# A change to a kernel

A Trainium2 kernel in Tile for eight cores. Each change is traced through the code before it is run; then its result is given, and at the end why.

## The inputs

From the reference program:

~~~python
D_MODEL = 1024
BATCH = 1
SEQ = 512
DEPTH = 1
DEC_BATCH = 1
DEC_SEQ = 256
PAST_LEN = 128
N_META = 16
MLA_HEADS = 8
QK_NOPE = 64
QK_ROPE = 32
V_HEAD = 64
Q_LORA = 384
KV_LORA = 256
ROPE_THETA = 10000.0
Q_BLOCK = 128
GDN_HEADS = 8
GDN_DK = 64
GDN_DV = 64
CONV_K = 4
CHUNK = 64
MLA_W = MLA_HEADS * V_HEAD
GDN_W = GDN_HEADS * GDN_DV
MIX_W = MLA_W + GDN_W
QKV_W = GDN_HEADS * (2 * GDN_DK + GDN_DV)
D_FF = 4 * D_MODEL
IN_SPLITS = (Q_LORA, KV_LORA, QK_ROPE, QKV_W, GDN_W, GDN_HEADS, GDN_HEADS, GDN_HEADS, GDN_HEADS)
N_IN = Q_LORA + KV_LORA + QK_ROPE + QKV_W + GDN_W + 4 * GDN_HEADS
DN_ALPHA = (2 * DEPTH) ** 0.25
DN_BETA = (8 * DEPTH) ** -0.25
LN_EPS = 1e-5
RMS_EPS = 1e-6
kernel_name = 'hymba_mla_bigdn_deepnorm_encoder'
_drawn_inputs = setup_float32
def setup_float32(seed: int = 0) -> dict:
    key = jax.random.key(0)
    ks = jax.random.split(key, 32)
    f32 = jnp.float32
    def nrm(i, shape, scale):
        return jax.random.normal(ks[i], shape, f32) * scale
    def gain(i, shape):
        return 1.0 + 0.02 * jax.random.normal(ks[i], shape, f32)
    def dt_bias(i):
        dt = jnp.exp(jax.random.uniform(ks[i], (DEPTH, GDN_HEADS), f32, np.log(1e-3), np.log(1e-1)))
        return dt + jnp.log(-jnp.expm1(-dt))
    return {
        'x_prompt': nrm(0, (BATCH, SEQ, D_MODEL), 1.0),
        'x_sample': nrm(1, (DEC_BATCH, DEC_SEQ, D_MODEL), 1.0),
        'meta_tokens': nrm(2, (N_META, D_MODEL), 1.0),
        'ln_in_g': gain(3, (D_MODEL,)),
        'ln_in_b': nrm(4, (D_MODEL,), 0.02),
        'w_in': nrm(5, (DEPTH, D_MODEL, N_IN), D_MODEL ** -0.5),
        'g_cq': gain(6, (DEPTH, Q_LORA)),
        'g_ckv': gain(7, (DEPTH, KV_LORA)),
        'w_uq': nrm(8, (DEPTH, Q_LORA, MLA_HEADS * (QK_NOPE + QK_ROPE)), Q_LORA ** -0.5),
        'w_uk': nrm(9, (DEPTH, KV_LORA, MLA_HEADS * QK_NOPE), KV_LORA ** -0.5),
        'w_uv': nrm(10, (DEPTH, KV_LORA, MLA_HEADS * V_HEAD), KV_LORA ** -0.5),
        'conv_w': nrm(11, (DEPTH, CONV_K, QKV_W), CONV_K ** -0.5),
        'a_log_f': jnp.log(jax.random.uniform(ks[12], (DEPTH, GDN_HEADS), f32, 1.0, 16.0)),
        'a_log_b': jnp.log(jax.random.uniform(ks[13], (DEPTH, GDN_HEADS), f32, 1.0, 16.0)),
        'dt_bias_f': dt_bias(14),
        'dt_bias_b': dt_bias(15),
        'gdn_norm_g': gain(16, (DEPTH, GDN_DV)),
        'w_out': nrm(17, (DEPTH, MIX_W, D_MODEL), MIX_W ** -0.5 * DN_BETA),
        'ln1_g': gain(18, (DEPTH, D_MODEL)),
        'ln1_b': nrm(19, (DEPTH, D_MODEL), 0.02),
        'w_ff1': nrm(20, (DEPTH, D_MODEL, D_FF), D_MODEL ** -0.5),
        'w_ff2': nrm(21, (DEPTH, D_FF, D_MODEL), D_FF ** -0.5 * DN_BETA),
        'ln2_g': gain(22, (DEPTH, D_MODEL)),
        'ln2_b': nrm(23, (DEPTH, D_MODEL), 0.02),
    }
def setup_float32(seed=0):
    import zlib
    import numpy as np
    out = dict(_drawn_inputs(seed))
    spreads = {}
    factors = {'ln_in_g': 2.747,
     'g_cq': 8.0,
     'g_ckv': 8.0,
     'a_log_b': 2.977,
     'gdn_norm_g': 8.0,
     'ln1_g': 2.772,
     'ln1_b': 2.706,
     'ln2_g': 2.819,
     'ln2_b': 2.909}
    for name, (base, spread) in spreads.items():
        noise = np.random.default_rng([zlib.crc32(name.encode()), seed]).standard_normal(out[name].shape)
        drawn = base * np.exp(spread * noise) if base else spread * noise
        out[name] = __import__('jax').numpy.asarray(drawn.astype(out[name].dtype))
    for name, factor in factors.items():
        out[name] = (out[name] * factor).astype(out[name].dtype)
    return out
def setup_inputs():
    return {k: jnp.asarray(v).astype(jnp.bfloat16) for k, v in setup_float32(0).items()}
~~~

## The kernel

This version passes the check below. Parts that the changes do not touch are left out, as marked.

~~~python
import numpy as np
import ml_dtypes
from contextlib import ExitStack
import concourse.bass as bass
from concourse import mybir
from concourse.kernels.custom_comms.mesh import tile_mesh_allgather_device, tile_mesh_alltoall_device
ALL = ("core_a", "core_b", "hbm")
G = [list(range(8))]
AF = mybir.ActivationFunctionType
OP = mybir.AluOpType
BF = mybir.dt.bfloat16
FH = mybir.dt.float16
F32 = mybir.dt.float32
ALPHA = 2.0 ** 0.25
def input_shard_spec():
    return {
        "x_prompt": (None, ALL, None),
        "x_sample": (None, ALL, None),
        "meta_tokens": (ALL, None),
        "w_uq": (None, None, ALL),
        "w_uk": (None, None, ALL),
        "w_uv": (None, None, ALL),
    }
# ... lines 24 to 51 left out
    def pack(d, dt):
        offs, cols, o = {}, [], 0
        for k, v in d.items():
            v = np.asarray(v, np.float32)
            sh = v.shape[1:]
            n = int(np.prod(sh))
            offs[k] = (o, sh)
            cols.append(v.reshape(128, n))
            o += n
        return np.concatenate(cols, 1).astype(dt), offs
# ... lines 62 to 66 left out
    own = np.zeros((8, 100, 64), np.float32)
# ... lines 68 to 78 left out
def kernel(tc, ins, outs):
    nc = tc.nc
    (cf_np, cf_o), (cb_np, cb_o) = _consts()
    own_np, qt_np = _rope_np()
    cf_d = nc.inline_tensor(cf_np, name="cf_const")
    cb_d = nc.inline_tensor(cb_np, name="cb_const")
    own_d = nc.inline_tensor(own_np, name="ropeown_const")
    qt_d = nc.inline_tensor((qt_np * 96.0 ** -0.5).astype(np.float32), name="ropeq_const")
    act = nc.scalar.activation
    V = nc.vector
    P_ = nc.gpsimd
    mm = nc.tensor.matmul
    with ExitStack() as es:
        sb = es.enter_context(tc.sbuf_pool(name="sb", bufs=1))
        ps = es.enter_context(tc.psum_pool(name="ps", bufs=1))
        gs = ExitStack()
        gp = gs.enter_context(tc.sbuf_pool(name="gp", bufs=1))
        def K(shape, dt, name, tag=None):
            return sb.tile(shape, dt, name=name, tag=tag or name)
        def T(shape, dt, name, tag=None):
            return gp.tile(shape, dt, name=name, tag=tag or name)
        NB = {"mm": 3, "tr": 2, "ml": 1, "oo": 1}
        def PS(shape, dt=F32, tag="mm"):
            return ps.tile(shape, dt, name="p_" + tag, tag=tag, bufs=NB[tag])
        nc.scalar.preload_act_table_set("natural_log_exp_and_others")
        x = T([100, 1024], BF, "x")
        nc.sync.dma_start(out=x[0:64, :], in_=ins["x_prompt"][0])
        nc.scalar.dma_start(out=x[64:96, :], in_=ins["x_sample"][0])
        nc.sync.dma_start(out=x[96:98, :], in_=ins["meta_tokens"][:, :])
        nc.scalar.dma_start(out=x[98:100, :], in_=ins["meta_tokens"][:, :])
        cb = K([128, cb_np.shape[1]], BF, "cb")
        nc.sync.dma_start(out=cb[:], in_=cb_d[:, :])
        def view(tile_, o):
            off, sh = o
            n = int(np.prod(sh))
            a = tile_[:, off:off + n]
            return a.rearrange("p (a b) -> p a b", a=sh[0]) if len(sh) == 2 else a
        B = {k: view(cb, o) for k, o in cb_o.items()}
        ident = B["ident"]
        vecs = K([37, 128], BF, "vecs")
        for name, r0, n in (("ln_in_g", 0, 8), ("ln_in_b", 8, 8)):
            nc.scalar.dma_start(out=vecs[r0:r0 + n, :], in_=ins[name].rearrange("(k p) -> k p", p=128))
        for name, r0, n in (("g_cq", 32, 3), ("g_ckv", 35, 2), ("ln1_g", 16, 8), ("ln1_b", 24, 8)):
            nc.sync.dma_start(out=vecs[r0:r0 + n, :], in_=ins[name][0].rearrange("(k p) -> k p", p=128))
        pid = nc.sync.partition_id()
        w_in = ins["w_in"][0]
        wv = w_in.rearrange("(k p) n -> p k n", p=128)
        wl = K([128, 8, 704], BF, "wl", "slA")
        nc.sync.dma_start(out=wl[:, :, 0:384], in_=wv[:, :, 0:384])
        nc.sync.dma_start(out=wl[:, :, 384:416], in_=wv[:, :, 2720:2752])
        nc.sync.dma_start(out=wl[:, :, 416:448], in_=wv[:, :, 640:672])
        nc.sync.dma_start(out=wl[:, :, 448:704], in_=wv[:, :, 384:640])
        gb = T([100, 16], BF, "gb")
        ga = T([100, 16], BF, "ga")
        for d, nm in enumerate("fb"):
            nc.scalar.dma_start(out=gb[:, 8 * d:8 * d + 8], in_=ins["dt_bias_" + nm][0:1, :].broadcast_to([100, 8]))
            nc.scalar.dma_start(out=ga[:, 8 * d:8 * d + 8], in_=ins["a_log_" + nm][0:1, :].broadcast_to([100, 8]))
        own = T([100, 64], F32, "own")
        nc.sync.dma_start(out=own[:], in_=own_d[bass.ds(pid * 100, 100), :])
        wh = T([128, 8, 256], BF, "wh")
        for j in range(4):
            nc.sync.dma_start(out=wh[:, :, 64 * j:64 * j + 64], in_=wv[:, :, bass.ds(672 + 512 * j + pid * 64, 64)])
        cw = T([4, 3, 64], BF, "cw")
        for j in range(3):
            nc.sync.dma_start(out=cw[:, j, :], in_=ins["conv_w"][0][:, bass.ds(512 * j + pid * 64, 64)])
        cf = T([128, cf_np.shape[1]], F32, "cf")
        nc.sync.dma_start(out=cf[:], in_=cf_d[:, :])
        Fc = {k: view(cf, o) for k, o in cf_o.items()}
        gng = T([64, 1], BF, "gng")
        nc.sync.dma_start(out=gng[:], in_=ins["gdn_norm_g"][0].rearrange("(p o) -> p o", o=1))
        wuq = T([128, 3, 128], BF, "wuq")
        wqv = ins["w_uq"][0].rearrange("(k p) n -> p k n", p=128)
        nc.sync.dma_start(out=wuq[:, :, 0:96], in_=wqv)
        nc.sync.dma_start(out=wuq[:, :, 96:112], in_=wqv[:, :, 80:96])
        nc.sync.dma_start(out=wuq[:, :, 112:128], in_=wqv[:, :, 64:80])
        wuk = T([128, 2, 64], BF, "wuk")
        nc.sync.dma_start(out=wuk[:], in_=ins["w_uk"][0].rearrange("(k p) n -> p k n", p=128))
        wuv = T([128, 2, 64], BF, "wuv")
        nc.sync.dma_start(out=wuv[:], in_=ins["w_uv"][0].rearrange("(k p) n -> p k n", p=128))
        rq = T([128, 768], F32, "rq")
        nc.sync.dma_start(out=rq[64:128, :], in_=qt_d[:, :])
        identh_t = K([128, 128], FH, "identh")
        V.tensor_copy(identh_t[:], ident)
        identh = identh_t[:]
        eps = K([128, 4], F32, "eps")
        V.memset(eps[:, 0:1], 1e-5)
        V.memset(eps[:, 1:2], 1e-6)
        V.memset(eps[0:64, 2:3], float(np.log(0.125)))
        V.memset(eps[64:128, 2:3], 0.0)
        V.memset(eps[:, 3:4], 1.0)
        def ln_rs(st, n, tag):
            mv = K([128, 2], F32, "mv" + tag)
            V.bn_aggr(mv[0:n, :], st[0:n, :, :].rearrange("p a b -> p (a b)"))
            rs = K([128, 2], F32, "rs" + tag)
            act(rs[0:n, 0:1], mv[0:n, 1:2], AF.Ln, bias=eps[0:n, 0:1])
            act(rs[0:n, 1:2], rs[0:n, 0:1], AF.Exp, scale=-0.5)
            return mv, rs
        st0 = K([128, 2, 6], F32, "st0")
        for i in range(2):
            V.bn_stats(st0[0:100, i, :], x[:, 512 * i:512 * i + 512])
        mv, rs = ln_rs(st0, 100, "0")
        xn = K([100, 1024], FH, "xn")
        for i in range(2):
            V.tensor_scalar(xn[:, 512 * i:512 * i + 512], x[:, 512 * i:512 * i + 512], mv[0:100, 0:1], rs[0:100, 1:2], OP.subtract, OP.mult)
        pv = PS([128, 128], BF, "oo")
        nc.tensor.transpose(pv[:, 0:37], vecs[:], ident[0:37, 0:37])
        vc = K([128, 37], F32, "vc")
        V.tensor_copy(vc[:], pv[:, 0:37])
        hT = T([128, 2, 4, 100], FH, "hT")
        hG = K([128, 2, 8, 4, 100], FH, "hG", "slB")
        with tc.collective(replica_groups=G, shared_outs=[hG[:]], sems=2) as cc:
            incs = []
            for hh in range(2):
                pt = PS([128, 4, 128], FH, "tr")
                for k in range(4):
                    kk = 4 * hh + k
                    nc.tensor.transpose(pt[:, k, 0:100], xn[:, 128 * kk:128 * kk + 128], identh[0:100, 0:100])
                for k in range(4):
                    kk = 4 * hh + k
                    if hh:
                        act(hT[:, hh, k, :], pt[:, k, 0:100], AF.Identity, scale=vc[:, kk:kk + 1], bias=vc[:, 8 + kk:9 + kk])
                    else:
                        V.tensor_scalar(hT[:, hh, k, :], pt[:, k, 0:100], vc[:, kk:kk + 1], vc[:, 8 + kk:9 + kk], OP.mult, OP.add)
                incs.append(cc.remote_dma_broadcast_einops(hG[:, hh], hT[:, hh], remote_sem=cc.sems[hh], repeat="R p k t -> S p R k t"))
            for hh in range(2):
                cc.wait_inc(cc.sems[hh], 16, acquire=[hG[:, hh]])
        pl1 = PS([128, 512])
        pl2 = PS([128, 512])
        for k in range(8):
            mm(pl1[0:100, 0:448], hT[:, k // 4, k % 4, :], wl[:, k, 0:448], start=k == 0, stop=k == 7)
        for k in range(8):
            mm(pl2[0:100, 0:256], hT[:, k // 4, k % 4, :], wl[:, k, 448:704], start=k == 0, stop=k == 7)
        lat = T([100, 6, 128], FH, "lat")
        ss = T([100, 4], F32, "ss")
        junk = T([100, 384], F32, "junk", "zr")
        Z = T([100, 32], F32, "Z")
        az = T([100, 32], F32, "az")
        C = T([100, 32], F32, "C")
        kr = T([100, 32], F32, "kr")
        kr2 = T([100, 32], F32, "kr2")
        act(C[:, 0:16], ga[:], AF.Exp)
        P_.tensor_scalar(C[:, 0:16], C[:, 0:16], -1.0 / 16, 1.0, OP.mult, OP.mult)
        V.memset(C[:, 16:32], -1.0)
        V.tensor_tensor(Z[:, 0:16], pl1[0:100, 384:400], gb[:], OP.add)
        V.tensor_scalar_mul(Z[:, 16:32], pl1[0:100, 400:416], -1.0)
        V.tensor_copy(kr[:], pl1[0:100, 416:448])
        act(junk[:, 0:384], pl1[0:100, 0:384], AF.Square, accum_out=ss[:, 0:1])
        act(junk[:, 0:256], pl2[0:100, 0:256], AF.Square, accum_out=ss[:, 1:2])
        act(ss[:, 2:3], ss[:, 0:1], AF.Ln, scale=1.0 / 384, bias=eps[0:100, 1:2])
        act(ss[:, 3:4], ss[:, 1:2], AF.Ln, scale=1.0 / 256, bias=eps[0:100, 1:2])
        act(ss[:, 2:4], ss[:, 2:4], AF.Exp, scale=-0.5)
        act(az[:], Z[:], AF.Abs)
        act(az[:], az[:], AF.Exp, scale=-1.0)
        act(az[:], az[:], AF.Ln, bias=eps[0:100, 3:4])
        nc.scalar.preload_act_table_set("silu_and_others")
        P_.tensor_tensor(kr2[:, 0:16], kr[:, 16:32], own[:, 32:48], OP.mult)
        P_.tensor_tensor(kr2[:, 16:32], kr[:, 0:16], own[:, 48:64], OP.mult)
        P_.tensor_tensor(kr[:], kr[:], own[:, 0:32], OP.mult)
        for j in range(2):
            P_.tensor_tensor(lat[:, 5, 64 + 32 * j:96 + 32 * j], kr[:], kr2[:], OP.add)
        latf = lat[:].rearrange("p a b -> p (a b)")
        V.tensor_scalar_mul(latf[:, 0:384], pl1[0:100, 0:384], ss[:, 2:3])
        V.tensor_scalar_mul(latf[:, 384:640], pl2[0:100, 0:256], ss[:, 3:4])
        V.scalar_tensor_tensor(az[:], Z[:], 0.0, az[:], OP.max, OP.add)
        V.tensor_tensor(az[:], az[:], C[:], OP.mult)
        V.tensor_scalar_max(az[:], az[:], -60000.0)
        V.tensor_copy(lat[:, 5, 0:32], az[:])
        V.tensor_tensor(lat[:, 5, 32:64], az[:], lat[:, 5, 0:32], OP.subtract)
        latT = T([128, 6, 100], FH, "latT")
        for hh in range(2):
            pt = PS([128, 4, 128], FH, "tr")
            for k in range(3):
                kk = 3 * hh + k
                nc.tensor.transpose(pt[:, k, 0:100], lat[:, kk, :], identh[0:100, 0:100])
            for k in range(3):
                kk = 3 * hh + k
                if hh == 0:
                    act(latT[:, kk, :], pt[:, k, 0:100], AF.Copy, scale=vc[:, 32 + kk:33 + kk])
                elif kk < 5:
                    V.tensor_scalar_mul(latT[:, kk, :], pt[:, k, 0:100], vc[:, 32 + kk:33 + kk])
                else:
                    V.tensor_copy(latT[:, kk, :], pt[:, k, 0:100])
        latG = K([128, 8, 6, 100], FH, "latG", "slC")
        tile_mesh_allgather_device(tc, latG[:], latT[:], "R p k t -> S p R k t", replica_groups=G)
        pcw = PS([128, 2, 4], BF, "oo")
        nc.tensor.transpose(pcw[:, 0, :], cw[:, 0:2, :].rearrange("p a b -> p (a b)"), ident[0:4, 0:4])
        nc.tensor.transpose(pcw[0:64, 1, :], cw[:, 2, :], ident[0:4, 0:4])
        cwT = T([128, 2, 4], F32, "cwT")
# ... lines 267 to 275 left out
        for j in range(4):
            V.tensor_copy(sel[:, j:j + 1], ident[:, bass.ds(8 * j + pidv, 1)])
            V.tensor_copy(sel2[:, j:j + 1], ident[:, bass.ds(32 + 8 * j + pidv, 1)])
        V.tensor_tensor(sel[:], sel[:], sel2[:], OP.add)
        xc = T([128, 2, 806], BF, "xc")
        V.memset(xc[:], 0.0)
        zg = T([64, 768], BF, "zg")
        zr = T([64, 768], F32, "zr")
        for m in (1, 0):
            pA = PS([128, 512])
            pB = PS([128, 512])
            for k in range(8):
                h_ = hG[:, k // 4, :, k % 4, :]
                lw = wh[:, k, 128 * m:128 * m + 128]
                mm(pA[:], lw, h_[:, :, 0:64], start=k == 0, stop=k == 7)
                mm(pB[:, 0:256], lw, h_[:, :, 64:96], start=k == 0, stop=k == 7, skip_group_check=True)
                mm(pB[:, 256:288], lw, h_[:, :, 96:100].rearrange("p r (s t) -> p s r t", s=2), start=False, stop=k == 7, skip_group_check=True)
            n = 128 if m == 0 else 64
            if m == 0:
                act(xc[0:n, m, 17:529], pA[0:n, :], AF.Copy)
# ... lines 296 to 300 left out
            if m == 1:
                act(zr[:, 0:512], pA[64:128, :], AF.Silu)
                act(zr[:, 512:768], pB[64:128, 0:256], AF.Silu)
# ... lines 304 to 321 left out
        rk = T([128, 800], BF, "rk")
        lnr = T([128, 800], F32, "lnr")
        kq = T([64, 2, 800], BF, "kq")
        for c0, c1 in ((0, 512), (512, 800)):
            V.tensor_tensor(sq[:, c0:c1], yqk[:, c0:c1], yqk[:, c0:c1], OP.mult)
        for c0, c1 in ((0, 512), (512, 800)):
            pn = PS([128, 512])
            mm(pn[:, 0:c1 - c0], B["bones"], sq[:, c0:c1], start=True, stop=True)
            act(lnr[:, c0:c1], pn[:, 0:c1 - c0], AF.Ln, bias=eps[:, 1:2])
            act(rk[:, c0:c1], lnr[:, c0:c1], AF.Exp, scale=-0.5, bias=eps[:, 2:3])
            V.tensor_tensor(kq[:, 0, c0:c1], yqk[64:128, c0:c1], rk[64:128, c0:c1], OP.mult)
            V.tensor_tensor(kq[:, 1, c0:c1], yqk[0:64, c0:c1], rk[0:64, c0:c1], OP.mult)
        kt = T([128, 7, 192], BF, "kt")
# ... lines 335 to 347 left out
        lc = T([128, 3, 800], FH, "lc")
        def lccopy(j, e):
            e(lc[:, j, 0:512].rearrange("p (r t) -> p r t", r=8), latG[:, :, 3 + j, 0:64])
            e(lc[:, j, 512:768].rearrange("p (r t) -> p r t", r=8), latG[:, :, 3 + j, 64:96])
            e(lc[:, j, 768:800].rearrange("p (s r t) -> p s r t", s=2, r=8), latG[:, :, 3 + j, 96:100].rearrange("p r (s t) -> p s r t", s=2))
# ... lines 353 to 355 left out
        wo = K([128, 8, 1024], BF, "wo")
        wf1 = []
        for j in range(8):
            wf1.append(K([128, 8, 512], BF, "wf1_%d" % j, {0: "slA", 1: "slB", 2: "slC"}.get(j)))
        for t in [wo] + wf1[3:]:
            P_.memset(t[0:1, 0, 0:2], 0.0)
        wov = ins["w_out"][0].rearrange("(b h p) n -> b p h n", b=2, p=64)
        wf1v = ins["w_ff1"][0].rearrange("(k p) n -> p k n", p=128)
        for j in (0, 1):
            nc.sync.dma_start(out=wf1[j][:], in_=wf1v[:, :, 512 * j:512 * j + 512])
        nc.sync.dma_start(out=wo[64:128, :, :], in_=wov[0])
        nc.sync.dma_start(out=wo[0:64, :, :], in_=wov[1])
        for j in (3, 4, 5, 6, 7, 2):
            nc.sync.dma_start(out=wf1[j][:], in_=wf1v[:, :, 512 * j:512 * j + 512])
        mixS = K([128, 8, 96], BF, "mixS")
        mixG = K([128, 8, 96], BF, "mixG")
        def mixv(rows, seq):
            return mixS[rows, :, 0:64] if seq == 0 else mixS[rows, :, 64:96]
        def mla():
# ... lines 375 to 377 left out
            for which, c0, n in (("P", 0, 512), ("S", 512, 256)):
                pq = PS([128, 512], F32, "ml")
                for k in range(3):
                    src = latG[:, :, k, 0:64] if which == "P" else latG[:, :, k, 64:96]
# ... lines 382 to 404 left out
            for seq, c0, nk, qts in ((0, 0, 512, 4), (1, 512, 256, 2)):
# ... lines 406 to 419 left out
                for kt_ in range(qts + 1):
# ... lines 421 to 425 left out
                    PT = T([128, 4, 128], FH, "PT", "PT%d" % (kt_ % 2))
# ... lines 427 to 435 left out
        def gdn():
# ... lines 437 to 445 left out
            GL = T([128, 6, 2, 132], F32, "GL")[:, :, :, 0:128]
# ... lines 447 to 474 left out
            AT = T([64, 6, 2, 64], BF, "AT")
            QeT = T([64, 6, 2, 128], BF, "QeT", "lnr")
            GR = [(g, 128, 4) for g in range(3)] + [(3, 32, 1)]
            st = [dict() for _ in GR]
            def W(tag, g, shape):
                return T(shape, BF, "w%s%d" % (tag, g))
            def f4(a):
                return a.rearrange("p (c d) t -> p c d t", d=2)
            def mask(nm_, g, P):
                if g == 3:
                    return B[nm_][0:32, 0:1, 0:32]
                return B[nm_].unsqueeze(1).to_broadcast([128, 2, 2, 128])
            def m4(a, g):
                return a if g == 3 else f4(a)
            def expand(out, src, P, nm, e=V):
                e.tensor_tensor(out.rearrange("p m (b j) -> p m b j", j=16),
                                src.unsqueeze(2).to_broadcast([P, nm, P // 16, 16]),
                                B["blk16"][0:P, 0:P].rearrange("p (b j) -> p b j", j=16).unsqueeze(1).to_broadcast([P, nm, P // 16, 16]),
                                OP.mult)
# ... lines 494 to 540 left out
            yield
            def scale(out, in_, s_, d):
                P_.tensor_tensor(out[:, :, d, :], in_, s_.unsqueeze(2).to_broadcast([128, 6, 64]), OP.mult)
            for d in range(2):
# ... lines 545 to 687 left out
            S = {(0, 0): Sm[:, 0, :], (4, 0): Sm[:, 2, :]}
# ... lines 689 to 734 left out
        tile_mesh_alltoall_device(tc, mixG[:], mixS[:], replica_groups=G)
        gs.close()
        gp = es.enter_context(tc.sbuf_pool(name="tail", bufs=1, reuse_waits="tile"))
        def bcast_row(ap, name):
            t = T([96, 1024], BF, name)
            nc.scalar.dma_start(out=t[:], in_=ap.rearrange("(o f) -> o f", o=1).broadcast_to([96, 1024]))
            return t
# ... lines 742 to 747 left out
        for t in wf2:
            P_.memset(t[0:1, 0, 0:2], 0.0)
# ... lines 750 to 754 left out
        g2 = bcast_row(ins["ln2_g"][0], "g2")
        b2 = bcast_row(ins["ln2_b"][0], "b2")
        r1 = T([96, 1024], F32, "r1")
        st1 = K([128, 2, 6], F32, "st1")
        for hh in range(2):
# ... lines 760 to 765 left out
        mv, rs = ln_rs(st1, 96, "1")
        xn1 = T([96, 1024], BF, "xn1")
        h1T = T([128, 8, 96], BF, "h1T")
        for hh in range(2):
# ... lines 770 to 784 left out
        hid = T([128, 32, 96], BF, "hid")
# ... lines 786 to 793 left out
        r2 = T([96, 1024], F32, "r2", "r1")
        st2 = K([128, 2, 6], F32, "st2")
        for hh in range(2):
# ... lines 797 to 802 left out
        mv, rs = ln_rs(st2, 96, "2")
        yo = T([96, 2, 512], BF, "yo")
        yG = K([96, 2, 8, 512], BF, "yG", "wo")
        t2 = T([96, 1024], F32, "t2", "hres")
        with tc.collective(replica_groups=G, shared_outs=[yG[:]], sems=2) as cc:
            for hh in range(2):
                cs = slice(512 * hh, 512 * hh + 512)
                V.tensor_scalar(t2[:, cs], r2[:, cs], mv[0:96, 0:1], rs[0:96, 1:2], OP.subtract, OP.mult)
                V.tensor_tensor(t2[:, cs], t2[:, cs], g2[:, cs], OP.mult)
                V.tensor_tensor(yo[:, hh, :], t2[:, cs], b2[:, cs], OP.add)
                cc.remote_dma_broadcast_einops(yG[:, hh], yo[:, hh], remote_sem=cc.sems[hh], repeat="R p f -> S p R f")
            for hh in range(2):
                cc.wait_inc(cc.sems[hh], 16, acquire=[yG[:, hh]])
        for hh in range(2):
# ... lines 817 to 820 left out
~~~

## The check

Each version is built for the chip and then run in the instruction-level simulator with its race detector on. The run must end, and the outputs must be finite and agree with the reference within bounds. A version can fail by a data race, a semaphore race, a deadlock, NaN or inf, wrong values, a read of memory that it has not written, or a refusal by the build. The simulator fills memory that was never written with NaN and refuses most reads of bytes that still belong to an earlier tile. Tile gives a tile its slot at its first write; tiles of one tag take their slots in the order in which the code first writes them, while other ready work may be reordered; a deadlock over slots is found when the kernel is built. The race detector takes semaphore waits and drains, with what follows from them, as order. Queue order serves between TensorE's matmuls and transposes, except in the row-tile case below; on another engine it does not order a compute instruction's write after an earlier compute instruction's read, whatever the distance. It also counts as data races, when nothing orders them, two engines on one PSUM bank and 32-partition quadrant, reads included; two matmuls from different row tiles of one tiling mode into one bank and quadrant; and two Pool instructions in which different Q7 cores both read or both write the same 16 partitions, the cores being counted from each operand's start partition. A wait on an engine's compute instruction covers its earlier compute instructions. Most reads of SBUF or PSUM bytes last written under another tensor's name are refused, padding included.

## Change 1, to the kernel above

~~~diff
--- before.py
+++ after.py
@@ -100,72 +100,82 @@
         NB = {"mm": 3, "tr": 2, "ml": 1, "oo": 1}
         def PS(shape, dt=F32, tag="mm"):
             return ps.tile(shape, dt, name="p_" + tag, tag=tag, bufs=NB[tag])
-        nc.scalar.preload_act_table_set("natural_log_exp_and_others")
+        pin = tc.keep_in_program_order
         x = T([100, 1024], BF, "x")
-        nc.sync.dma_start(out=x[0:64, :], in_=ins["x_prompt"][0])
-        nc.scalar.dma_start(out=x[64:96, :], in_=ins["x_sample"][0])
-        nc.sync.dma_start(out=x[96:98, :], in_=ins["meta_tokens"][:, :])
-        nc.scalar.dma_start(out=x[98:100, :], in_=ins["meta_tokens"][:, :])
+        identt = K([128, 128], BF, "identt")
+        ident = identt[:]
         cb = K([128, cb_np.shape[1]], BF, "cb")
-        nc.sync.dma_start(out=cb[:], in_=cb_d[:, :])
+        cf = T([128, cf_np.shape[1]], F32, "cf")
         def view(tile_, o):
             off, sh = o
             n = int(np.prod(sh))
             a = tile_[:, off:off + n]
             return a.rearrange("p (a b) -> p a b", a=sh[0]) if len(sh) == 2 else a
         B = {k: view(cb, o) for k, o in cb_o.items()}
-        ident = B["ident"]
-        vecs = K([37, 128], BF, "vecs")
-        for name, r0, n in (("ln_in_g", 0, 8), ("ln_in_b", 8, 8)):
-            nc.scalar.dma_start(out=vecs[r0:r0 + n, :], in_=ins[name].rearrange("(k p) -> k p", p=128))
-        for name, r0, n in (("g_cq", 32, 3), ("g_ckv", 35, 2), ("ln1_g", 16, 8), ("ln1_b", 24, 8)):
-            nc.sync.dma_start(out=vecs[r0:r0 + n, :], in_=ins[name][0].rearrange("(k p) -> k p", p=128))
-        pid = nc.sync.partition_id()
+        Fc = {k: view(cf, o) for k, o in cf_o.items()}
+        vecs = K([16, 128], BF, "vecs")
+        vecl = K([21, 128], BF, "vecl")
+        wh = T([128, 8, 256], BF, "wh")
+        wl = K([128, 8, 704], BF, "wl", "slA")
+        gb = T([100, 16], BF, "gb")
+        ga = T([100, 16], BF, "ga")
+        own = T([100, 64], F32, "own")
+        cw = T([4, 3, 64], BF, "cw")
+        gng = T([64, 1], BF, "gng")
+        wuq = T([128, 3, 128], BF, "wuq")
+        wuk = T([128, 2, 64], BF, "wuk")
+        wuv = T([128, 2, 64], BF, "wuv")
+        rq = T([128, 768], F32, "rq")
+        identh_t = K([128, 128], FH, "identh")
+        identh = identh_t[:]
+        eps = K([128, 4], F32, "eps")
+        xc = T([128, 2, 806], BF, "xc")
+        hT = T([128, 2, 4, 100], FH, "hT")
+        hG = K([128, 2, 8, 4, 100], FH, "hG", "slB")
+        latT = T([128, 6, 100], FH, "latT")
+        latG = K([128, 2, 8, 3, 100], FH, "latG", "slC")
+        mixS = K([128, 8, 96], BF, "mixS")
+        mixG = K([128, 8, 96], BF, "mixG")
+        wo = K([128, 8, 1024], BF, "wo")
+        wf1 = []
         w_in = ins["w_in"][0]
         wv = w_in.rearrange("(k p) n -> p k n", p=128)
-        wl = K([128, 8, 704], BF, "wl", "slA")
-        nc.sync.dma_start(out=wl[:, :, 0:384], in_=wv[:, :, 0:384])
-        nc.sync.dma_start(out=wl[:, :, 384:416], in_=wv[:, :, 2720:2752])
-        nc.sync.dma_start(out=wl[:, :, 416:448], in_=wv[:, :, 640:672])
-        nc.sync.dma_start(out=wl[:, :, 448:704], in_=wv[:, :, 384:640])
-        gb = T([100, 16], BF, "gb")
-        ga = T([100, 16], BF, "ga")
-        for d, nm in enumerate("fb"):
-            nc.scalar.dma_start(out=gb[:, 8 * d:8 * d + 8], in_=ins["dt_bias_" + nm][0:1, :].broadcast_to([100, 8]))
-            nc.scalar.dma_start(out=ga[:, 8 * d:8 * d + 8], in_=ins["a_log_" + nm][0:1, :].broadcast_to([100, 8]))
-        own = T([100, 64], F32, "own")
-        nc.sync.dma_start(out=own[:], in_=own_d[bass.ds(pid * 100, 100), :])
-        wh = T([128, 8, 256], BF, "wh")
+        wqv = ins["w_uq"][0].rearrange("(k p) n -> p k n", p=128)
+        ccs = ExitStack()
+        cc = ccs.enter_context(tc.collective(replica_groups=G, shared_outs=[hG[:], latG[:], mixG[:]], sems=5))
+        ms = ExitStack()
+        ms.enter_context(tc.manual_schedule(engines={mybir.EngineType.PE, mybir.EngineType.DVE, mybir.EngineType.Activation, mybir.EngineType.Pool, mybir.EngineType.SP}))
+        nc.sync.dma_start(out=x[0:64, :], in_=ins["x_prompt"][0])
+        nc.scalar.dma_start(out=x[64:96, :], in_=ins["x_sample"][0])
+        for j in range(2):
+            nc.sync.dma_start(out=x[96 + 2 * j:98 + 2 * j, :], in_=ins["meta_tokens"][:, :])
+        nc.scalar.dma_start(out=identt[:], in_=cb_d[:, 0:128])
+        nc.scalar.preload_act_table_set("natural_log_exp_and_others")
+        for name, r0, n in (("ln_in_g", 0, 8), ("ln_in_b", 8, 8)):
+            nc.sync.dma_start(out=vecs[r0:r0 + n, :], in_=ins[name].rearrange("(k p) -> k p", p=128))
+        pid = nc.sync.partition_id()
         for j in range(4):
             nc.sync.dma_start(out=wh[:, :, 64 * j:64 * j + 64], in_=wv[:, :, bass.ds(672 + 512 * j + pid * 64, 64)])
-        cw = T([4, 3, 64], BF, "cw")
+        nc.sync.dma_start(out=wl[:, :, 0:32], in_=wv[:, :, 2720:2752])
+        nc.sync.dma_start(out=wl[:, :, 32:64], in_=wv[:, :, 640:672])
+        nc.sync.dma_start(out=wl[:, :, 64:320], in_=wv[:, :, 384:640])
+        for d, nm in enumerate("fb"):
+            nc.gpsimd.dma_start(out=gb[:, 8 * d:8 * d + 8], in_=ins["dt_bias_" + nm][0:1, :].broadcast_to([100, 8]))
+            nc.gpsimd.dma_start(out=ga[:, 8 * d:8 * d + 8], in_=ins["a_log_" + nm][0:1, :].broadcast_to([100, 8]))
+        for name, r0, n in (("g_cq", 16, 3), ("g_ckv", 19, 2)):
+            nc.gpsimd.dma_start(out=vecl[r0:r0 + n, :], in_=ins[name][0].rearrange("(k p) -> k p", p=128))
+        for name, r0, n in (("ln1_g", 0, 8), ("ln1_b", 8, 8)):
+            nc.gpsimd.dma_start(out=vecl[r0:r0 + n, :], in_=ins[name][0].rearrange("(k p) -> k p", p=128))
         for j in range(3):
             nc.sync.dma_start(out=cw[:, j, :], in_=ins["conv_w"][0][:, bass.ds(512 * j + pid * 64, 64)])
-        cf = T([128, cf_np.shape[1]], F32, "cf")
-        nc.sync.dma_start(out=cf[:], in_=cf_d[:, :])
-        Fc = {k: view(cf, o) for k, o in cf_o.items()}
-        gng = T([64, 1], BF, "gng")
+        nc.sync.dma_start(out=own[:], in_=own_d[bass.ds(pid * 100, 100), :])
         nc.sync.dma_start(out=gng[:], in_=ins["gdn_norm_g"][0].rearrange("(p o) -> p o", o=1))
-        wuq = T([128, 3, 128], BF, "wuq")
-        wqv = ins["w_uq"][0].rearrange("(k p) n -> p k n", p=128)
-        nc.sync.dma_start(out=wuq[:, :, 0:96], in_=wqv)
-        nc.sync.dma_start(out=wuq[:, :, 96:112], in_=wqv[:, :, 80:96])
-        nc.sync.dma_start(out=wuq[:, :, 112:128], in_=wqv[:, :, 64:80])
-        wuk = T([128, 2, 64], BF, "wuk")
-        nc.sync.dma_start(out=wuk[:], in_=ins["w_uk"][0].rearrange("(k p) n -> p k n", p=128))
-        wuv = T([128, 2, 64], BF, "wuv")
-        nc.sync.dma_start(out=wuv[:], in_=ins["w_uv"][0].rearrange("(k p) n -> p k n", p=128))
-        rq = T([128, 768], F32, "rq")
-        nc.sync.dma_start(out=rq[64:128, :], in_=qt_d[:, :])
-        identh_t = K([128, 128], FH, "identh")
-        V.tensor_copy(identh_t[:], ident)
-        identh = identh_t[:]
-        eps = K([128, 4], F32, "eps")
         V.memset(eps[:, 0:1], 1e-5)
         V.memset(eps[:, 1:2], 1e-6)
         V.memset(eps[0:64, 2:3], float(np.log(0.125)))
         V.memset(eps[64:128, 2:3], 0.0)
         V.memset(eps[:, 3:4], 1.0)
+        V.memset(xc[:], 0.0)
         def ln_rs(st, n, tag):
             mv = K([128, 2], F32, "mv" + tag)
             V.bn_aggr(mv[0:n, :], st[0:n, :, :].rearrange("p a b -> p (a b)"))
@@ -177,38 +187,35 @@
         for i in range(2):
             V.bn_stats(st0[0:100, i, :], x[:, 512 * i:512 * i + 512])
         mv, rs = ln_rs(st0, 100, "0")
+        act(identh, ident, AF.Copy)
         xn = K([100, 1024], FH, "xn")
+        vc = K([128, 37], F32, "vc")
+        pv = PS([128, 2, 128], BF, "oo")
+        nc.tensor.transpose(pv[:, 0, 0:16], vecs[:], ident[0:16, 0:16])
+        V.tensor_copy(vc[:, 0:16], pv[:, 0, 0:16])
         for i in range(2):
             V.tensor_scalar(xn[:, 512 * i:512 * i + 512], x[:, 512 * i:512 * i + 512], mv[0:100, 0:1], rs[0:100, 1:2], OP.subtract, OP.mult)
-        pv = PS([128, 128], BF, "oo")
-        nc.tensor.transpose(pv[:, 0:37], vecs[:], ident[0:37, 0:37])
-        vc = K([128, 37], F32, "vc")
-        V.tensor_copy(vc[:], pv[:, 0:37])
-        hT = T([128, 2, 4, 100], FH, "hT")
-        hG = K([128, 2, 8, 4, 100], FH, "hG", "slB")
-        with tc.collective(replica_groups=G, shared_outs=[hG[:]], sems=2) as cc:
-            incs = []
-            for hh in range(2):
-                pt = PS([128, 4, 128], FH, "tr")
-                for k in range(4):
-                    kk = 4 * hh + k
-                    nc.tensor.transpose(pt[:, k, 0:100], xn[:, 128 * kk:128 * kk + 128], identh[0:100, 0:100])
-                for k in range(4):
-                    kk = 4 * hh + k
-                    if hh:
-                        act(hT[:, hh, k, :], pt[:, k, 0:100], AF.Identity, scale=vc[:, kk:kk + 1], bias=vc[:, 8 + kk:9 + kk])
-                    else:
-                        V.tensor_scalar(hT[:, hh, k, :], pt[:, k, 0:100], vc[:, kk:kk + 1], vc[:, 8 + kk:9 + kk], OP.mult, OP.add)
-                incs.append(cc.remote_dma_broadcast_einops(hG[:, hh], hT[:, hh], remote_sem=cc.sems[hh], repeat="R p k t -> S p R k t"))
-            for hh in range(2):
-                cc.wait_inc(cc.sems[hh], 16, acquire=[hG[:, hh]])
-        pl1 = PS([128, 512])
-        pl2 = PS([128, 512])
+        pts = []
+        for hh in range(2):
+            pt = PS([128, 4, 128], FH, "tr")
+            for k in range(4):
+                kk = 4 * hh + k
+                nc.tensor.transpose(pt[:, k, 0:100], xn[:, 128 * kk:128 * kk + 128], identh[0:100, 0:100])
+            pts.append(pt)
+        for hh in range(2):
+            for k in range(4):
+                kk = 4 * hh + k
+                if k == 3:
+                    act(hT[:, hh, k, :], pts[hh][:, k, 0:100], AF.Identity, scale=vc[:, kk:kk + 1], bias=vc[:, 8 + kk:9 + kk])
+                else:
+                    V.tensor_scalar(hT[:, hh, k, :], pts[hh][:, k, 0:100], vc[:, kk:kk + 1], vc[:, 8 + kk:9 + kk], OP.mult, OP.add)
+            cc.remote_dma_broadcast_einops(hG[:, hh], hT[:, hh], remote_sem=cc.sems[hh], repeat="R p k t -> S p R k t")
+            cc.wait_inc(cc.sems[hh], 16, acquire=[hG[:, hh]])
+        pl2 = PS([128, 512], F32, "ml")
         for k in range(8):
-            mm(pl1[0:100, 0:448], hT[:, k // 4, k % 4, :], wl[:, k, 0:448], start=k == 0, stop=k == 7)
-        for k in range(8):
-            mm(pl2[0:100, 0:256], hT[:, k // 4, k % 4, :], wl[:, k, 448:704], start=k == 0, stop=k == 7)
+            mm(pl2[0:100, 0:320], hT[:, k // 4, k % 4, :], wl[:, k, 0:320], start=k == 0, stop=k == 7)
         lat = T([100, 6, 128], FH, "lat")
+        latf = lat[:].rearrange("p a b -> p (a b)")
         ss = T([100, 4], F32, "ss")
         junk = T([100, 384], F32, "junk", "zr")
         Z = T([100, 32], F32, "Z")
@@ -218,49 +225,49 @@
         kr2 = T([100, 32], F32, "kr2")
         act(C[:, 0:16], ga[:], AF.Exp)
         P_.tensor_scalar(C[:, 0:16], C[:, 0:16], -1.0 / 16, 1.0, OP.mult, OP.mult)
-        V.memset(C[:, 16:32], -1.0)
-        V.tensor_tensor(Z[:, 0:16], pl1[0:100, 384:400], gb[:], OP.add)
-        V.tensor_scalar_mul(Z[:, 16:32], pl1[0:100, 400:416], -1.0)
-        V.tensor_copy(kr[:], pl1[0:100, 416:448])
-        act(junk[:, 0:384], pl1[0:100, 0:384], AF.Square, accum_out=ss[:, 0:1])
-        act(junk[:, 0:256], pl2[0:100, 0:256], AF.Square, accum_out=ss[:, 1:2])
-        act(ss[:, 2:3], ss[:, 0:1], AF.Ln, scale=1.0 / 384, bias=eps[0:100, 1:2])
-        act(ss[:, 3:4], ss[:, 1:2], AF.Ln, scale=1.0 / 256, bias=eps[0:100, 1:2])
-        act(ss[:, 2:4], ss[:, 2:4], AF.Exp, scale=-0.5)
+        P_.memset(C[:, 16:32], -1.0)
+        V.tensor_tensor(Z[:, 0:16], pl2[0:100, 0:16], gb[:], OP.add)
+        V.tensor_scalar_mul(Z[:, 16:32], pl2[0:100, 16:32], -1.0)
+        V.tensor_copy(kr[:], pl2[0:100, 32:64])
         act(az[:], Z[:], AF.Abs)
         act(az[:], az[:], AF.Exp, scale=-1.0)
         act(az[:], az[:], AF.Ln, bias=eps[0:100, 3:4])
-        nc.scalar.preload_act_table_set("silu_and_others")
+        act(junk[:, 0:256], pl2[0:100, 64:320], AF.Square, accum_out=ss[:, 1:2])
+        act(ss[:, 3:4], ss[:, 1:2], AF.Ln, scale=1.0 / 256, bias=eps[0:100, 1:2])
+        act(ss[:, 3:4], ss[:, 3:4], AF.Exp, scale=-0.5)
         P_.tensor_tensor(kr2[:, 0:16], kr[:, 16:32], own[:, 32:48], OP.mult)
         P_.tensor_tensor(kr2[:, 16:32], kr[:, 0:16], own[:, 48:64], OP.mult)
         P_.tensor_tensor(kr[:], kr[:], own[:, 0:32], OP.mult)
         for j in range(2):
-            P_.tensor_tensor(lat[:, 5, 64 + 32 * j:96 + 32 * j], kr[:], kr2[:], OP.add)
-        latf = lat[:].rearrange("p a b -> p (a b)")
-        V.tensor_scalar_mul(latf[:, 0:384], pl1[0:100, 0:384], ss[:, 2:3])
-        V.tensor_scalar_mul(latf[:, 384:640], pl2[0:100, 0:256], ss[:, 3:4])
+            P_.tensor_tensor(lat[:, 2, 64 + 32 * j:96 + 32 * j], kr[:], kr2[:], OP.add)
+        nc.tensor.transpose(pv[:, 1, 0:21], vecl[:], ident[0:21, 0:21])
+        V.tensor_copy(vc[:, 16:37], pv[:, 1, 0:21])
         V.scalar_tensor_tensor(az[:], Z[:], 0.0, az[:], OP.max, OP.add)
         V.tensor_tensor(az[:], az[:], C[:], OP.mult)
         V.tensor_scalar_max(az[:], az[:], -60000.0)
-        V.tensor_copy(lat[:, 5, 0:32], az[:])
-        V.tensor_tensor(lat[:, 5, 32:64], az[:], lat[:, 5, 0:32], OP.subtract)
-        latT = T([128, 6, 100], FH, "latT")
-        for hh in range(2):
-            pt = PS([128, 4, 128], FH, "tr")
-            for k in range(3):
-                kk = 3 * hh + k
-                nc.tensor.transpose(pt[:, k, 0:100], lat[:, kk, :], identh[0:100, 0:100])
-            for k in range(3):
-                kk = 3 * hh + k
-                if hh == 0:
-                    act(latT[:, kk, :], pt[:, k, 0:100], AF.Copy, scale=vc[:, 32 + kk:33 + kk])
-                elif kk < 5:
-                    V.tensor_scalar_mul(latT[:, kk, :], pt[:, k, 0:100], vc[:, 32 + kk:33 + kk])
-                else:
-                    V.tensor_copy(latT[:, kk, :], pt[:, k, 0:100])
-        latG = K([128, 8, 6, 100], FH, "latG", "slC")
-        tile_mesh_allgather_device(tc, latG[:], latT[:], "R p k t -> S p R k t", replica_groups=G)
-        pcw = PS([128, 2, 4], BF, "oo")
+        V.tensor_copy(lat[:, 2, 0:32], az[:])
+        V.tensor_tensor(lat[:, 2, 32:64], az[:], lat[:, 2, 0:32], OP.subtract)
+        V.tensor_scalar_mul(latf[:, 0:256], pl2[0:100, 64:320], ss[:, 3:4])
+        pt = PS([128, 4, 128], FH, "tr")
+        for k in range(3):
+            nc.tensor.transpose(pt[:, k, 0:100], lat[:, k, :], identh[0:100, 0:100])
+        for k in range(2):
+            V.tensor_scalar_mul(latT[:, k, :], pt[:, k, 0:100], vc[:, 35 + k:36 + k])
+        V.tensor_copy(latT[:, 2, :], pt[:, 2, 0:100])
+        cc.remote_dma_broadcast_einops(latG[:, 0], latT[:, 0:3, :], remote_sem=cc.sems[2], repeat="R p k t -> S p R k t")
+        cc.wait_inc(cc.sems[2], 16, acquire=[latG[:, 0]])
+        for t in (wl[0:1, 0:1, 320:321], cf[0:1, 0:1], cb[0:1, 0:1], wuq[0:1, 0:1, 0:1]):
+            P_.memset(t, 0.0)
+        nc.sync.dma_start(out=wl[:, :, 320:704], in_=wv[:, :, 0:384])
+        nc.sync.dma_start(out=cb[:], in_=cb_d[:, :])
+        nc.sync.dma_start(out=cf[:], in_=cf_d[:, :])
+        nc.sync.dma_start(out=wuq[:, :, 0:96], in_=wqv)
+        nc.sync.dma_start(out=wuq[:, :, 96:112], in_=wqv[:, :, 80:96])
+        nc.sync.dma_start(out=wuq[:, :, 112:128], in_=wqv[:, :, 64:80])
+        nc.sync.dma_start(out=wuk[:], in_=ins["w_uk"][0].rearrange("(k p) n -> p k n", p=128))
+        nc.sync.dma_start(out=wuv[:], in_=ins["w_uv"][0].rearrange("(k p) n -> p k n", p=128))
+        nc.sync.dma_start(out=rq[64:128, :], in_=qt_d[:, :])
+        pcw = PS([128, 2, 4], BF, "tr")
         nc.tensor.transpose(pcw[:, 0, :], cw[:, 0:2, :].rearrange("p a b -> p (a b)"), ident[0:4, 0:4])
         nc.tensor.transpose(pcw[0:64, 1, :], cw[:, 2, :], ident[0:4, 0:4])
         cwT = T([128, 2, 4], F32, "cwT")
@@ -277,19 +284,22 @@
             V.tensor_copy(sel[:, j:j + 1], ident[:, bass.ds(8 * j + pidv, 1)])
             V.tensor_copy(sel2[:, j:j + 1], ident[:, bass.ds(32 + 8 * j + pidv, 1)])
         V.tensor_tensor(sel[:], sel[:], sel2[:], OP.add)
-        xc = T([128, 2, 806], BF, "xc")
-        V.memset(xc[:], 0.0)
         zg = T([64, 768], BF, "zg")
         zr = T([64, 768], F32, "zr")
+        nc.scalar.preload_act_table_set("silu_and_others")
+        pAB = {1: (PS([128, 512]), PS([128, 512])), 0: (PS([128, 512]), PS([128, 512], F32, "oo"))}
+        for hh in range(2):
+            for m in (1, 0):
+                pA, pB = pAB[m]
+                for k in range(4):
+                    kk = 4 * hh + k
+                    h_ = hG[:, hh, :, k, :]
+                    lw = wh[:, kk, 128 * m:128 * m + 128]
+                    mm(pA[:], lw, h_[:, :, 0:64], start=kk == 0, stop=kk == 7)
+                    mm(pB[:, 0:256], lw, h_[:, :, 64:96], start=kk == 0, stop=kk == 7, skip_group_check=True)
+                    mm(pB[:, 256:288], lw, h_[:, :, 96:100].rearrange("p r (s t) -> p s r t", s=2), start=False, stop=kk == 7, skip_group_check=True)
         for m in (1, 0):
-            pA = PS([128, 512])
-            pB = PS([128, 512])
-            for k in range(8):
-                h_ = hG[:, k // 4, :, k % 4, :]
-                lw = wh[:, k, 128 * m:128 * m + 128]
-                mm(pA[:], lw, h_[:, :, 0:64], start=k == 0, stop=k == 7)
-                mm(pB[:, 0:256], lw, h_[:, :, 64:96], start=k == 0, stop=k == 7, skip_group_check=True)
-                mm(pB[:, 256:288], lw, h_[:, :, 96:100].rearrange("p r (s t) -> p s r t", s=2), start=False, stop=k == 7, skip_group_check=True)
+            pA, pB = pAB[m]
             n = 128 if m == 0 else 64
             if m == 0:
                 act(xc[0:n, m, 17:529], pA[0:n, :], AF.Copy)
@@ -299,8 +309,8 @@
             V.tensor_copy(xc[0:n, m, 1:17], pB[0:n, 256:272])
             V.tensor_copy(xc[0:n, m, 532:548], pB[0:n, 272:288])
             if m == 1:
+                act(zr[:, 512:768], pB[64:128, 0:256], AF.Silu)
                 act(zr[:, 0:512], pA[64:128, :], AF.Silu)
-                act(zr[:, 512:768], pB[64:128, 0:256], AF.Silu)
                 P_.tensor_scalar(zg[:], zr[:], gng[:, 0:1], 1.0, OP.mult, OP.mult)
         yqk = T([128, 800], BF, "yqk")
         yv = T([64, 800], BF, "yv")
@@ -319,18 +329,50 @@
             act(y[:, 0:512], cA[0:n, :], AF.Silu)
             act(y[:, 512:800], cB[0:n, 0:288], AF.Silu)
         nc.scalar.preload_act_table_set("natural_log_exp_and_others")
+        pl1 = PS([128, 512], F32, "ml")
+        for k in range(8):
+            mm(pl1[0:100, 0:384], hT[:, k // 4, k % 4, :], wl[:, k, 320:704], start=k == 0, stop=k == 7)
         rk = T([128, 800], BF, "rk")
         lnr = T([128, 800], F32, "lnr")
         kq = T([64, 2, 800], BF, "kq")
-        for c0, c1 in ((0, 512), (512, 800)):
+        LC = ((0, 512), (512, 800))
+        for c0, c1 in LC:
             V.tensor_tensor(sq[:, c0:c1], yqk[:, c0:c1], yqk[:, c0:c1], OP.mult)
-        for c0, c1 in ((0, 512), (512, 800)):
+        pns = []
+        for c0, c1 in LC:
             pn = PS([128, 512])
             mm(pn[:, 0:c1 - c0], B["bones"], sq[:, c0:c1], start=True, stop=True)
+            pns.append(pn)
+        for (c0, c1), pn in zip(LC, pns):
             act(lnr[:, c0:c1], pn[:, 0:c1 - c0], AF.Ln, bias=eps[:, 1:2])
             act(rk[:, c0:c1], lnr[:, c0:c1], AF.Exp, scale=-0.5, bias=eps[:, 2:3])
+        for c0, c1 in LC:
             V.tensor_tensor(kq[:, 0, c0:c1], yqk[64:128, c0:c1], rk[64:128, c0:c1], OP.mult)
             V.tensor_tensor(kq[:, 1, c0:c1], yqk[0:64, c0:c1], rk[0:64, c0:c1], OP.mult)
+        junk2 = T([100, 384], F32, "junk2", "zr")
+        act(junk2[:, 0:384], pl1[0:100, 0:384], AF.Square, accum_out=ss[:, 0:1])
+        act(ss[:, 2:3], ss[:, 0:1], AF.Ln, scale=1.0 / 384, bias=eps[0:100, 1:2])
+        act(ss[:, 2:3], ss[:, 2:3], AF.Exp, scale=-0.5)
+        V.tensor_scalar_mul(latf[:, 384:768], pl1[0:100, 0:384], ss[:, 2:3])
+        pt = PS([128, 4, 128], FH, "tr")
+        for k in range(3):
+            nc.tensor.transpose(pt[:, k, 0:100], lat[:, 3 + k, :], identh[0:100, 0:100])
+        for k in range(3):
+            V.tensor_scalar_mul(latT[:, 3 + k, :], pt[:, k, 0:100], vc[:, 32 + k:33 + k])
+        cc.remote_dma_broadcast_einops(latG[:, 1], latT[:, 3:6, :], remote_sem=cc.sems[3], repeat="R p k t -> S p R k t")
+        cc.wait_inc(cc.sems[3], 16, acquire=[latG[:, 1]])
+        for j in range(8):
+            wf1.append(K([128, 8, 512], BF, "wf1_%d" % j, {0: "slA", 1: "slB", 2: "slC"}.get(j)))
+        for t in [wo] + wf1[3:]:
+            P_.memset(t[0:1, 0, 0:2], 0.0)
+        wov = ins["w_out"][0].rearrange("(b h p) n -> b p h n", b=2, p=64)
+        wf1v = ins["w_ff1"][0].rearrange("(k p) n -> p k n", p=128)
+        for j in (0, 1):
+            nc.sync.dma_start(out=wf1[j][:], in_=wf1v[:, :, 512 * j:512 * j + 512])
+        nc.sync.dma_start(out=wo[64:128, :, :], in_=wov[0])
+        nc.sync.dma_start(out=wo[0:64, :, :], in_=wov[1])
+        for j in (3, 4, 5, 6, 7, 2):
+            nc.sync.dma_start(out=wf1[j][:], in_=wf1v[:, :, 512 * j:512 * j + 512])
         kt = T([128, 7, 192], BF, "kt")
         for c2 in range(4):
             pt = PS([128, 2, 192], BF, "tr")
@@ -345,30 +387,15 @@
                 act(kt[:, 2 * c2:2 * c2 + 2, :], pt[:], AF.Copy)
             else:
                 V.tensor_copy(kt[:, 2 * c2:2 * c2 + 2, :], pt[:])
+        ms.close()
         lc = T([128, 3, 800], FH, "lc")
         def lccopy(j, e):
-            e(lc[:, j, 0:512].rearrange("p (r t) -> p r t", r=8), latG[:, :, 3 + j, 0:64])
-            e(lc[:, j, 512:768].rearrange("p (r t) -> p r t", r=8), latG[:, :, 3 + j, 64:96])
-            e(lc[:, j, 768:800].rearrange("p (s r t) -> p s r t", s=2, r=8), latG[:, :, 3 + j, 96:100].rearrange("p r (s t) -> p s r t", s=2))
+            e(lc[:, j, 0:512].rearrange("p (r t) -> p r t", r=8), latG[:, 0, :, j, 0:64])
+            e(lc[:, j, 512:768].rearrange("p (r t) -> p r t", r=8), latG[:, 0, :, j, 64:96])
+            e(lc[:, j, 768:800].rearrange("p (s r t) -> p s r t", s=2, r=8), latG[:, 0, :, j, 96:100].rearrange("p r (s t) -> p s r t", s=2))
         lccopy(2, V.tensor_copy)
         lccopy(0, P_.tensor_copy)
         lccopy(1, P_.tensor_copy)
-        wo = K([128, 8, 1024], BF, "wo")
-        wf1 = []
-        for j in range(8):
-            wf1.append(K([128, 8, 512], BF, "wf1_%d" % j, {0: "slA", 1: "slB", 2: "slC"}.get(j)))
-        for t in [wo] + wf1[3:]:
-            P_.memset(t[0:1, 0, 0:2], 0.0)
-        wov = ins["w_out"][0].rearrange("(b h p) n -> b p h n", b=2, p=64)
-        wf1v = ins["w_ff1"][0].rearrange("(k p) n -> p k n", p=128)
-        for j in (0, 1):
-            nc.sync.dma_start(out=wf1[j][:], in_=wf1v[:, :, 512 * j:512 * j + 512])
-        nc.sync.dma_start(out=wo[64:128, :, :], in_=wov[0])
-        nc.sync.dma_start(out=wo[0:64, :, :], in_=wov[1])
-        for j in (3, 4, 5, 6, 7, 2):
-            nc.sync.dma_start(out=wf1[j][:], in_=wf1v[:, :, 512 * j:512 * j + 512])
-        mixS = K([128, 8, 96], BF, "mixS")
-        mixG = K([128, 8, 96], BF, "mixG")
         def mixv(rows, seq):
             return mixS[rows, :, 0:64] if seq == 0 else mixS[rows, :, 64:96]
         def mla():
@@ -378,7 +405,7 @@
             for which, c0, n in (("P", 0, 512), ("S", 512, 256)):
                 pq = PS([128, 512], F32, "ml")
                 for k in range(3):
-                    src = latG[:, :, k, 0:64] if which == "P" else latG[:, :, k, 64:96]
+                    src = latG[:, 1, :, k, 0:64] if which == "P" else latG[:, 1, :, k, 64:96]
                     mm(pq[:, 0:n], wuq[:, k, :], src, start=k == 0, stop=k == 2)
                 act(qT[0:64, c0:c0 + n], pq[0:64, 0:n], AF.Copy, scale=sc)
                 V.tensor_tensor(qT[64:128, c0:c0 + n], pq[64:128, 0:n], rq[64:128, c0:c0 + n], OP.mult)
@@ -732,7 +759,9 @@
             next(m, None)
         for _ in m:
             pass
-        tile_mesh_alltoall_device(tc, mixG[:], mixS[:], replica_groups=G)
+        cc.remote_dma_broadcast_einops(mixG[:], mixS[:], remote_sem=cc.sems[4], rearrange="R p S f -> S p R f")
+        cc.wait_inc(cc.sems[4], 16, acquire=[mixG[:]])
+        ccs.close()
         gs.close()
         gp = es.enter_context(tc.sbuf_pool(name="tail", bufs=1, reuse_waits="tile"))
         def bcast_row(ap, name):
@@ -746,7 +775,7 @@
         P_.tensor_tensor(hres[:], hres[:], bi[:], OP.add)
         wf2 = [T([128, 8, 512], BF, "wf2_%d" % j) for j in range(8)]
         for t in wf2:
-            P_.memset(t[0:1, 0, 0:2], 0.0)
+            pin(P_.memset(t[0:1, 0, 0:2], 0.0))
         wf2v = ins["w_ff2"][0].rearrange("(j k p) n -> j p k n", k=8, p=128)
         for j in range(8):
             nc.sync.dma_start(out=wf2[j][:], in_=wf2v[j % 4][:, :, 512 * (j // 4):512 * (j // 4) + 512])
@@ -782,6 +811,9 @@
         h1r = T([96, 1024], F32, "h1r")
         P_.tensor_tensor(h1r[:], xn1[:], g1[:], OP.mult)
         P_.tensor_tensor(h1r[:], h1r[:], b1[:], OP.add)
+        yo = T([96, 2, 512], BF, "yo")
+        yG = K([96, 2, 8, 512], BF, "yG", "wo")
+        cc = es.enter_context(tc.collective(replica_groups=G, shared_outs=[yG[:]], sems=2))
         hid = T([128, 32, 96], BF, "hid")
         for j in range(8):
             pf = PS([128, 4, 96])
@@ -801,18 +833,14 @@
             V.scalar_tensor_tensor(r2[:, cs], h1r[:, cs], ALPHA, po[0:96, :], OP.mult, OP.add)
             V.bn_stats(st2[0:96, hh, :], r2[:, cs])
         mv, rs = ln_rs(st2, 96, "2")
-        yo = T([96, 2, 512], BF, "yo")
-        yG = K([96, 2, 8, 512], BF, "yG", "wo")
         t2 = T([96, 1024], F32, "t2", "hres")
-        with tc.collective(replica_groups=G, shared_outs=[yG[:]], sems=2) as cc:
-            for hh in range(2):
-                cs = slice(512 * hh, 512 * hh + 512)
-                V.tensor_scalar(t2[:, cs], r2[:, cs], mv[0:96, 0:1], rs[0:96, 1:2], OP.subtract, OP.mult)
-                V.tensor_tensor(t2[:, cs], t2[:, cs], g2[:, cs], OP.mult)
-                V.tensor_tensor(yo[:, hh, :], t2[:, cs], b2[:, cs], OP.add)
-                cc.remote_dma_broadcast_einops(yG[:, hh], yo[:, hh], remote_sem=cc.sems[hh], repeat="R p f -> S p R f")
-            for hh in range(2):
-                cc.wait_inc(cc.sems[hh], 16, acquire=[yG[:, hh]])
+        for hh in range(2):
+            cs = slice(512 * hh, 512 * hh + 512)
+            V.tensor_scalar(t2[:, cs], r2[:, cs], mv[0:96, 0:1], rs[0:96, 1:2], OP.subtract, OP.mult)
+            V.tensor_tensor(t2[:, cs], t2[:, cs], g2[:, cs], OP.mult)
+            V.tensor_tensor(yo[:, hh, :], t2[:, cs], b2[:, cs], OP.add)
+            cc.remote_dma_broadcast_einops(yG[:, hh], yo[:, hh], remote_sem=cc.sems[hh], repeat="R p f -> S p R f")
+            cc.wait_inc(cc.sems[hh], 16, acquire=[yG[:, hh]])
         for hh in range(2):
             cs = slice(512 * hh, 512 * hh + 512)
             nc.sync.dma_start(out=outs[0][0].rearrange("(r p) f -> p r f", r=8)[:, :, cs], in_=yG[0:64, hh])
~~~

### Trace

1. The diff in order:
- Prologue: tiles are created early. `identt` is split from `cb`, `vecs` into 16 and 21 rows. `wl` columns are reordered, and the latent tile becomes `latG[128,2,8,3,100]`. One collective with `sems=5` covers `hG, latG, mixG`; a manual schedule covers five engines.
- LayerNorm: `identh` comes from ScalarE, `pv` has two halves, and two `tr` tiles are filled before evacuation.
- Latents: kv and gates first (`pl2`, tag "ml", columns 0:320), sent on `sems[2]`; `pcw` moves to "tr".
- Projection: four banks `pAB`, loop `hh` outermost.
- Query latent: `pl1` late, `junk2` on tag "zr", sent on `sems[3]`; the weight DMAs move before `kt`.
- `ms.close()`; new `latG` indices.
- `mixG` goes through `sems[4]`, then `ccs.close()`.
- Tail: pinned `wf2` memsets; `yo`, `yG` and the collective move up; waits follow each send.

2. Column map of `wl`. DMAs fill 0:32 (2720:2752), 32:64 (640:672), 64:320 (384:640) and later 320:704 (0:384). `pl2` 0:16 feeds `Z` with `gb`, 16:32 the negated half, 32:64 `kr`, 64:320 the kv latent. The old positions 384:400, 400:416, 416:448 and 448:704 held the same source columns. `pl1[0:100, 0:384]` reads `wl[:, k, 320:704]`. The values agree.

3. Vectors. `vecs` rows 0:16 go to `vc` 0:16. `vecl` has ln1_g at 0:8, ln1_b at 8:16, g_cq at 16:19, g_ckv at 19:21, landing at `vc` 16, 24, 32 and 35. The readers use `35 + k` for kv and `32 + k` for queries, which match. The 21-column bf16 transpose has an odd count; the Trainium skill's PSUM page says it zeroes the half-word after the last element. That is `pv[:, 1, 21]`, which nobody reads.

4. `ident = identt[:]` is loaded from `cb_d[:, 0:128]`. Is `ident` at offset 0 of `cb_o`? `_consts` is left out, so this is not decided by the printed lines. The `B` views still have `cb`, loaded before `B["bones"]` is read.

5. Do `pts[hh]` reads by VectorE (k 0..2) and ScalarE (k = 3) collide on a bank? Each tile is one bank, all quadrants. Tile puts waits between any same-bank pair of two engines within a tensor, and manual order removes no waits. ScalarE reads after VectorE's third read. The same holds for `pl2`, read by both engines.

6. PSUM slots under fixed engine order. "tr" has 2: the two `pts`, the lat `pt`, then `pcw`, each reader earlier in VectorE or ScalarE order. "oo": `pv` is last read by `V.tensor_copy(vc[:, 16:37], ...)`, before `pAB[0]`'s second tile is first written. "mm": three tiles are taken by `pAB`, exactly 3. "ml": `pl2` is last read at `latf[:, 0:256]`; `pl1` is written after the convolution. Total 3+2+1+1 = 7 slots. The two `pn` use "mm" after the convolution tiles. PE never needs a slot whose reader sits behind that PE instruction's consumer.

7. Accumulation with `hh` outside: kk = 0 has `start` on `pA` and on `pB[:, 0:256]`. The `256:288` matmul has `start=False`, finds bits cleared for the bank and overwrites. At kk = 3 the PE switches m, at kk = 4 it resumes without a start; the four tiles lie in different banks, so no start clears another group. kk = 7 ends it.

8. Collective sends. Each of the five semaphores gets one broadcast and one `wait_inc(..., 16)`, as the old ones did. Does waiting for half 0 before sending half 1 stall? Every core sends half 0 before its wait, so all reach 16. Half 1, `sems[2]`, `sems[3]` repeat that. No semaphore is met by two kinds of increment.

9. Latent blocks. `latf` 0:256 is blocks 0,1; block 2 holds gates and rope; 384:768 is blocks 3..5. `latT[:, 0:3]` goes to `latG[:, 0]`, `3:6` to `latG[:, 1]`. `lccopy(j)` reads group 0 index j (formerly 3+j), `mla` group 1 index k. Lines inside `mla` are partly left out; the printed reads agree. Later writes of `latT` 3..5 touch other bytes than the first send reads.

10. Tag "zr", one slot: `junk`, then `zr`, then `junk2`. `zr`'s last reader is Pool's `zg` multiply, issued in the projection loop; ScalarE's Square into `junk2` waits for it. Nothing before it on Pool needs that Square: no cycle.

11. The Pool memsets on `wl`, `cf`, `cb`, `wuq` precede DMAs on the same tiles, which gives a write after write that Tile waits for. The `wl` memset hits column 320, outside the 0:320 that PE reads. Pool writes only SBUF. `P_.memset(C[:, 16:32])` is disjoint from the exponent half, and VectorE's `az*C` waits for both.

12. Weight slots inside the manual block. `wf1_0` on slA needs `wl`'s last reader, the `pl1` matmuls, earlier. `wf1_1` on slB needs the `hG` matmuls, earlier. `wf1_2` on slC needs every `latG` read, yet `lccopy` and `mla` come after `ms.close()`. Can the fixed SP order make a cycle? The DMA for j = 2 is SP's last in the block: `(3, 4, 5, 6, 7, 2)`. The `latG` readers run on VectorE, Pool and PE and depend on `rq`, `wuq` and `cb`, whose DMAs stand earlier in SP order. The old text also placed this DMA ahead of `mla`'s reads. SP then blocks until `mla` has read group 1; the printed SP work behind it is `wf2` and the outputs, needed later. A cycle needs the block's end to be a barrier, which no printed line shows.

13. Does reusing `hG` while its collective stays open expose it to peers? All peers' bytes have landed at 16, and the sender sends each half once. `mixG` has its own slot from the start, so an early ready signal is sound. `mixS` is complete before its send.

14. Tail: `yG` takes "wo", whose out-projection readers are traced before the collective opens. `yo` is in the tail pool, since `T` reads the rebound `gp`. `es` closes `cc` before the pools and after the `yG` reads. `sems=2` with two sends and two waits remains. `xc` memset moves ahead of all writes; `rq` is read only at 64:128. Added tiles are about 512 bytes per partition.

15. Weighing. No wrong index, unwritten read or double group was found. The riskiest access is the `wf1[2]` DMA over `latG` from within the ordered block; the order `(3, 4, 5, 6, 7, 2)`, last on SP, closes it as far as printed lines go. A slot deadlock at build is the leading alternative. The forecast is a pass.

Verdict before the run: it passes the check (chance of passing: 66 in 100).

### Result

The version passed the check.

## Why change 1 passed

A near version deadlocked:

~~~text
concourse.bass_interp.DeadlockException: Deadlock detected!
Tile zr_302 (needed by I-360, InstActivation from kernel.py::312) is waiting for a slot of tag 'zr' (without tag= or offset=, a tile's tag is its name) of pool 'gp' (bufs=1); all of that tag's slots are held by junk_220.
Tile p_mm_370 (needed by I-372, InstMatmult from kernel.py::323) is waiting for a slot of tag 'mm' of pool 'ps' (bufs=3); all of that tag's slots are held by p_mm_304, p_mm_305, p_mm_306.
Tile wf1_0_450 (needed by I-464, InstDMACopy from kernel.py::370) is waiting for a slot of tag 'slA' of pool 'sb' (bufs=1); all of that tag's slots are held by wl_110.
[cut]
~~~

From that version to this one:

~~~diff
--- before.py
+++ after.py
@@ -350,5 +350,6 @@
             V.tensor_tensor(kq[:, 0, c0:c1], yqk[64:128, c0:c1], rk[64:128, c0:c1], OP.mult)
             V.tensor_tensor(kq[:, 1, c0:c1], yqk[0:64, c0:c1], rk[0:64, c0:c1], OP.mult)
-        act(junk[:, 0:384], pl1[0:100, 0:384], AF.Square, accum_out=ss[:, 0:1])
+        junk2 = T([100, 384], F32, "junk2", "zr")
+        act(junk2[:, 0:384], pl1[0:100, 0:384], AF.Square, accum_out=ss[:, 0:1])
         act(ss[:, 2:3], ss[:, 0:1], AF.Ln, scale=1.0 / 384, bias=eps[0:100, 1:2])
         act(ss[:, 2:3], ss[:, 2:3], AF.Exp, scale=-0.5)
~~~

The tightest place is tag "zr", with `bufs=1`. Three tiles share it, in first-write order: `junk`, `zr`, `junk2`. `junk`'s last access is the Square of `pl2`, ahead of `act(zr[:, 512:768], pB[64:128, 0:256], AF.Silu)` on ScalarE, so `junk` can be released. `zr` is last read by the `zg` multiply on Pool. The late Square of `pl1` writes `junk2`, whose slot waits for that multiply, and nothing that the multiply needs comes after the Square.

In the near version the late Square still wrote `junk[:, 0:384]`. That kept `junk` alive past the Silu, while `tc.manual_schedule` fixes ScalarE's order with the Silu first. The message names it: `zr_302`, needed by I-360, waits for a slot "held by junk_220". The other two lines likely follow from it. The three `p_mm` tiles held are likely those of `pAB`, whose evacuation is not finished, since ScalarE's reads of them stand at or behind the blocked Silu; the matmul waiting for "mm" then holds back the `pl1` matmuls in TensorE's order, and they are the last readers of `wl_110`, for which `wf1_0` waits.

The starting kernel wrote `junk` only in two Squares, both before `zr`. The rule comes from the message and the stated check: a slot is free only after its holder's last access. A deadlock at build gives no program, so nothing reaches a chip.

The trace in hindsight. Step 10 decided it: it ordered `junk`, `zr`, `junk2` and found that Pool needs nothing from the late Square. It never said that a second use of `junk` would close a cycle.

Step 8 is false in "waiting for half 0 before sending half 1": `wait_inc` executes nothing and holds no engine by default; this core's later accesses of `hG[:, hh]` wait for the count, and the second send goes from `hT[:, 1]` into `hG[:, 1]`, so it was never held by the first wait.

Its "as the old ones did" is shown for `hG` only: the old exchanges of `latG` and `mixG` were in library helpers that are not printed. Step 4 left the offset of `ident` open, since `_consts` is omitted, and step 9 rested partly on the omitted lines of `mla`. Step 12's remark on the block's end was a guess.

The pass settles, for the simulator, that `ident` suits offset 0 and that the `wf1[2]` write over `latG` makes no cycle.

To carry over. When a change fixes engine order and moves one use of a scratch tile past the first write of another tile in the same single-slot tag, check that the earlier tile's last access still precedes that write. If it does not, and the late use stands behind that write in the fixed order of one engine, the slots deadlock; giving the late use a tile of its own is a cure, as here.
